# Dilated attention, bounded path: per-head double buffering of the exponent tables, separate probability buffers, and a new staging plan for the output-projection weights

A Trainium2 kernel in Tile, reviewed for correctness before it was run.

## The reference

~~~python
import math
import jax, jax.numpy as jnp
from jax import lax
import numpy as np
D_MODEL = 1024
BATCH = 1
SEQ = 1024
DEPTH = 1
HEAD_DIM = 64
N_HEADS_A = 8
N_KV_A = 2
GQA_GROUP = N_HEADS_A // N_KV_A
N_HEADS_B = 8
WIDTH_A = N_HEADS_A * HEAD_DIM
WIDTH_B = N_HEADS_B * HEAD_DIM
KV_WIDTH_A = N_KV_A * HEAD_DIM
IN_WIDTH = WIDTH_A + 2 * KV_WIDTH_A + 3 * WIDTH_B
D_FF = 2816
CONV_WIDTH = 3
GRID_W = 64
ROPE_THETA = 10000.0
ROPE_AXIS_DIM = HEAD_DIM // 2
Q_BLOCK = 128
DIL_BLOCK = 64
DILATED_PATTERNS = ((128, 1), (512, 4), (2048, 16))
NORM_EPS = 1e-6
NEG_INF = -1e30
kernel_name = "hybrid_gqa_axialrope_dilated_alibi_convffn"
def rms_norm(x, g):
    xf = x.astype(jnp.float32)
    y = xf * lax.rsqrt(jnp.mean(xf * xf, axis=-1, keepdims=True) + NORM_EPS)
    return (y * g.astype(jnp.float32)).astype(x.dtype)
def axial_rope_tables(seq_len):
    rows = seq_len // GRID_W
    row = jnp.repeat(jnp.arange(rows, dtype=jnp.float32), GRID_W)
    col = jnp.tile(jnp.arange(GRID_W, dtype=jnp.float32), rows)
    inv = ROPE_THETA ** (-jnp.arange(0, ROPE_AXIS_DIM, 2, dtype=jnp.float32) / ROPE_AXIS_DIM)
    ang_r = row[:, None] * inv[None, :]
    ang_c = col[:, None] * inv[None, :]
    return jnp.cos(ang_r), jnp.sin(ang_r), jnp.cos(ang_c), jnp.sin(ang_c)
def _rotate(u, c, s):
    half = u.shape[-1] // 2
    u1, u2 = u[..., :half], u[..., half:]
    c = c[:, None, :]
    s = s[:, None, :]
    return jnp.concatenate([u1 * c - u2 * s, u2 * c + u1 * s], axis=-1)
def apply_axial_rope(x, tables):
    cos_r, sin_r, cos_c, sin_c = tables
    xf = x.astype(jnp.float32)
    out = jnp.concatenate([_rotate(xf[..., :ROPE_AXIS_DIM], cos_r, sin_r),
                           _rotate(xf[..., ROPE_AXIS_DIM:], cos_c, sin_c)], axis=-1)
    return out.astype(x.dtype)
def global_gqa_attention(q, k, v):
    b, s = q.shape[0], q.shape[1]
    nb = s // Q_BLOCK
    qg = q.reshape(b, nb, Q_BLOCK, N_KV_A, GQA_GROUP, HEAD_DIM).transpose(1, 0, 2, 3, 4, 5)
    scale = HEAD_DIM ** -0.5
    def block(qb):
        sc = jnp.einsum('bqkgd,bskd->bkgqs', qb, k, preferred_element_type=jnp.float32) * scale
        p = jax.nn.softmax(sc, axis=-1)
        return jnp.einsum('bkgqs,bskd->bqkgd', p.astype(v.dtype), v)
    o = lax.map(block, qg)
    return o.transpose(1, 0, 2, 3, 4, 5).reshape(b, s, WIDTH_A)
def alibi_slopes(n_heads):
    return 2.0 ** (-8.0 * jnp.arange(1, n_heads + 1, dtype=jnp.float32) / n_heads)
def dilated_window_attention(q, k, v, window, dilation, slopes):
    b, s, h, hd = q.shape
    d = dilation
    n_side = (window // 2) // d
    L = s // d
    nb = -(-L // DIL_BLOCK)
    Lp = nb * DIL_BLOCK
    def strided(a):
        return a.reshape(b, L, d, h, hd).transpose(0, 2, 1, 3, 4)
    qs = jnp.pad(strided(q), ((0, 0), (0, 0), (0, Lp - L), (0, 0), (0, 0)))
    qb = qs.reshape(b, d, nb, DIL_BLOCK, h, hd)
    def banded(a):
        ap = jnp.pad(strided(a), ((0, 0), (0, 0), (DIL_BLOCK, Lp - L + DIL_BLOCK), (0, 0), (0, 0)))
        ap = ap.reshape(b, d, nb + 2, DIL_BLOCK, h, hd)
        return jnp.concatenate([ap[:, :, :-2], ap[:, :, 1:-1], ap[:, :, 2:]], axis=3)
    kw = banded(k)
    vw = banded(v)
    qi = jnp.arange(DIL_BLOCK)[:, None]
    kj = jnp.arange(3 * DIL_BLOCK)[None, :]
    off = kj - DIL_BLOCK - qi
    key_idx = jnp.arange(nb)[:, None, None] * DIL_BLOCK - DIL_BLOCK + kj[None]
    valid = (jnp.abs(off) <= n_side)[None] & (key_idx >= 0) & (key_idx < L)
    dist = (jnp.abs(off) * d).astype(jnp.float32)
    bias = jnp.where(valid[:, None], -slopes[None, :, None, None] * dist[None, None],
                     NEG_INF)
    sc = jnp.einsum('brnqhd,brnkhd->brnhqk', qb, kw, preferred_element_type=jnp.float32)
    sc = sc * (hd ** -0.5) + bias[None, None]
    lse = jax.nn.logsumexp(sc, axis=-1)
    p = jnp.exp(sc - lse[..., None])
    o = jnp.einsum('brnhqk,brnkhd->brnqhd', p.astype(v.dtype), vw)
    o = o.reshape(b, d, Lp, h, hd)[:, :, :L].transpose(0, 2, 1, 3, 4).reshape(b, s, h, hd)
    lse = lse.transpose(0, 1, 2, 4, 3).reshape(b, d, Lp, h)[:, :, :L]
    lse = lse.transpose(0, 2, 1, 3).reshape(b, s, h)
    return o, lse
def dilated_mixture_attention(q, k, v):
    slopes = alibi_slopes(N_HEADS_B)
    outs, lses = [], []
    for window, dilation in DILATED_PATTERNS:
        o, lse = dilated_window_attention(q, k, v, window, dilation, slopes)
        outs.append(o)
        lses.append(lse)
    w = jax.nn.softmax(jnp.stack(lses, axis=0), axis=0)
    o = jnp.sum(w[..., None].astype(q.dtype) * jnp.stack(outs, axis=0), axis=0)
    return o.reshape(q.shape[0], q.shape[1], WIDTH_B)
def conv_ffn(h, w_up, conv_w, conv_b, w_down):
    u = h @ w_up
    c = u.shape[-1]
    u = lax.conv_general_dilated(u, conv_w[:, None, :].astype(u.dtype), window_strides=(1,),
                                 padding=((CONV_WIDTH // 2, CONV_WIDTH // 2),),
                                 dimension_numbers=('NWC', 'WIO', 'NWC'),
                                 feature_group_count=c) + conv_b
    gate, val = u[..., :D_FF], u[..., D_FF:]
    return (jax.nn.gelu(gate) * val) @ w_down
def setup_inputs(seed: int = 0) -> dict:
    key = jax.random.key(seed)
    ks = jax.random.split(key, 16)
    f32 = jnp.float32
    def gain(k, n):
        return 1.0 + 0.05 * jax.random.normal(k, (n,), f32)
    return {
        "x": jax.random.normal(ks[0], (BATCH, SEQ, D_MODEL), f32),
        "norm1_g": gain(ks[1], D_MODEL),
        "w_in": jax.random.normal(ks[2], (D_MODEL, IN_WIDTH), f32) * D_MODEL ** -0.5,
        "qa_norm_g": gain(ks[3], HEAD_DIM),
        "ka_norm_g": gain(ks[4], HEAD_DIM),
        "qb_norm_g": gain(ks[5], HEAD_DIM),
        "kb_norm_g": gain(ks[6], HEAD_DIM),
        "outa_norm_g": gain(ks[7], WIDTH_A),
        "outb_norm_g": gain(ks[8], WIDTH_B),
        "w_out": jax.random.normal(ks[9], (WIDTH_A + WIDTH_B, D_MODEL), f32) * (WIDTH_A + WIDTH_B) ** -0.5,
        "norm2_g": gain(ks[10], D_MODEL),
        "w_up": jax.random.normal(ks[11], (D_MODEL, 2 * D_FF), f32) * D_MODEL ** -0.5,
        "conv_w": jax.random.normal(ks[12], (CONV_WIDTH, 2 * D_FF), f32) * CONV_WIDTH ** -0.5,
        "conv_b": 0.02 * jax.random.normal(ks[13], (2 * D_FF,), f32),
        "w_down": jax.random.normal(ks[14], (D_FF, D_MODEL), f32) * D_FF ** -0.5,
    }
def reference(x, norm1_g, w_in, qa_norm_g, ka_norm_g, qb_norm_g, kb_norm_g,
              outa_norm_g, outb_norm_g, w_out, norm2_g, w_up, conv_w, conv_b, w_down):
    b, s, _ = x.shape
    tables = axial_rope_tables(s)
    for _layer in range(DEPTH):
        hn = rms_norm(x, norm1_g)
        proj = hn @ w_in
        o1 = WIDTH_A
        o2 = o1 + KV_WIDTH_A
        o3 = o2 + KV_WIDTH_A
        o4 = o3 + WIDTH_B
        o5 = o4 + WIDTH_B
        qa = proj[..., :o1].reshape(b, s, N_HEADS_A, HEAD_DIM)
        ka = proj[..., o1:o2].reshape(b, s, N_KV_A, HEAD_DIM)
        va = proj[..., o2:o3].reshape(b, s, N_KV_A, HEAD_DIM)
        qb = proj[..., o3:o4].reshape(b, s, N_HEADS_B, HEAD_DIM)
        kb = proj[..., o4:o5].reshape(b, s, N_HEADS_B, HEAD_DIM)
        vb = proj[..., o5:].reshape(b, s, N_HEADS_B, HEAD_DIM)
        qa = apply_axial_rope(rms_norm(qa, qa_norm_g), tables)
        ka = apply_axial_rope(rms_norm(ka, ka_norm_g), tables)
        out_a = global_gqa_attention(qa, ka, va)
        out_b = dilated_mixture_attention(rms_norm(qb, qb_norm_g), rms_norm(kb, kb_norm_g), vb)
        mixed = jnp.concatenate([rms_norm(out_a, outa_norm_g), rms_norm(out_b, outb_norm_g)], axis=-1)
        x = x + mixed @ w_out
        x = x + conv_ffn(rms_norm(x, norm2_g), w_up, conv_w, conv_b, w_down)
    return x
_drawn_inputs = setup_inputs
def setup_inputs(seed=0):
    import zlib
    import numpy as np
    out = dict(_drawn_inputs(seed))
    spreads = {}
    factors = {'conv_b': 4.717}
    for name, (base, spread) in spreads.items():
        noise = np.random.default_rng([zlib.crc32(name.encode()), seed]).standard_normal(out[name].shape)
        drawn = base * np.exp(spread * noise) if base else spread * noise
        out[name] = __import__('jax').numpy.asarray(drawn.astype(out[name].dtype))
    for name, factor in factors.items():
        out[name] = (out[name] * factor).astype(out[name].dtype)
    return out
~~~

## The kernel before

This version passed the check below.

Parts that the change does not touch are left out, as marked.

~~~python
from contextlib import ExitStack
import numpy as np
import concourse.bass as bass
import concourse.bacc as _bacc
import concourse.tile as _tile
from concourse import mybir
from concourse._compat import with_exitstack
from concourse.bass_utils import run_bass_kernel_spmd as _run
F32 = mybir.dt.float32
F32R = mybir.dt.float32r
BF = mybir.dt.bfloat16
AF = mybir.ActivationFunctionType
OP = mybir.AluOpType
AX = mybir.AxisListType
S = 1024
D = 1024
HD = 64
FF = 2816
NBLK = FF // 128
NPAIR = NBLK
EPS = 1e-6
NEG = -1e30
PATTERNS = ((128, 1), (512, 4), (2048, 16))
O_IDF = 0
O_GA = 128
O_GB = 384
O_OG = 448
O_CW = 512
O_SM = 688
O_QAB = 832
O_F = O_QAB + 8192
NF = O_F + 9240
O_LIM = O_F + 9232
LIMIT = 256.0
R_XT = 0
R_K2A = 16384
R_KHA = R_K2A + 2048
R_W = R_KHA + 6144
R_IDR = R_W + 10240
NR = R_IDR + 128
# ... lines 41 to 44 left out
SM_MC = O_SM + 24
SM_T = O_SM + 40
R_A = {1: 0, 7: 4096, 6: 8192, 4: 12288, 5: 16384, 2: 20480, 3: 24576}
R_WR = 28672
R_KNA = 2048
F_TMP = O_F
F_UA = O_F + 1024
F_WA = (O_F + 2048, O_F + 4096)
F_WC = O_F + 6144
F_JNK = O_F + 4096
F_CST = O_F + 4608
F_KVT = O_F + 5120
F_KSQ = O_F + 4096
F_ROPE = O_F + 8192
R_QD = R_XT
R_QLN = R_XT + 1024
R_Q2A = R_XT + 2048
R_QLA = R_XT + 3072
R_PH = R_XT + 4096
R_PL = R_XT + 6144
R_VB = R_XT + 8192
R_QLB = (R_XT + 1024, R_XT + 10240)
R_KN = R_XT + 12288
R_VA = R_XT + 9248
R_PHB = (R_PH, R_PH + 1024, R_XT + 1024)
R_PLB = (R_PL, R_PL + 1024, R_XT + 3072)
F_PB = (O_F, O_F + 2560)
F_OT = O_F + 1024
R_SET = (R_W, R_K2A)
R_TAB = (R_XT + 13312, R_XT + 14464)
F_P = O_F
F_OS = O_F + 1536
F_VA = O_F + 2560
F_TMX = (O_F + 3616, O_F + 4960)
F_KN = (O_F + 6304, O_F + 6816)
F_VBN = O_F + 7328
F_JK2 = (O_F + 7840, O_F + 8056)
F_VCN = O_F + 8192
F_CNT = O_F + 8720
F_TEE = (O_F + 7840, O_F + 8752)
F_PD = (O_F, O_F + 4640)
F_VCB = O_F + 8224
R_JK3 = R_XT + 13312
R_WO = [R_W + 8192, R_K2A + 6144, R_W, R_W + 2048, R_W + 4096, R_K2A, R_K2A + 2048, R_K2A + 4096]
F_X = O_F
F_G2 = O_F + 3584
F_HN = O_F + 4608
F_JK3 = O_F + 7840
F_WOR = [O_F + o for o in (4960, 4960, 2560, 3616, 6304, 4960, 2560, 6304)]
R_T2 = R_W
R_T3 = R_K2A
R_T4 = R_W + 4096
R_OP = [R_W + 8192, R_W + 9216, R_K2A + 6144, R_K2A + 7168, R_K2A + 4096, R_K2A + 5120]
F_UR = [O_F + 5632, O_F + 6656, O_F + 7680, O_F + 2560]
F_S = [O_QAB + 3072, O_QAB + 3584, O_F + 2048]
F_TA = [O_QAB, O_QAB, O_QAB, O_QAB + 2560]
F_TD = [O_QAB + 512 * i for i in (1, 2, 3, 4)]
F_U2 = O_QAB + 2560
F_U = [O_QAB + 1024 * i for i in (4, 6, 5, 7)]
F_ACC = [O_QAB, O_QAB + 1024, O_F, O_F + 1024, O_F + 3584, O_F + 4608]
R_D = [o + 2048 * i for o in (R_T2, R_T3, R_T4) for i in range(2)]
F_DR = F_UR
F_D2 = F_S
F_T = [O_QAB + 4096 + 512 * i for i in range(8)] + [O_F + 512 * i for i in range(3)]
C_11 = [O_F + 3584 + 512 * i for i in range(4)]
C_22 = [O_QAB + 512 * i for i in range(4)]
C_12 = [O_QAB + 2048, O_QAB + 2560, O_F + 1536, O_F + 8704]
@with_exitstack
def tile_encoder_layer(ctx, tc, x, w_in, gains, outg, norm1_g, norm2_g, w_out, w_up, conv_w, conv_b,
                       w_down, ident, rope, tmx, tbc, cnt, tee, out):
    nc = tc.nc
    pool = ctx.enter_context(tc.tile_pool(name="arena", bufs=1))
    pspool = ctx.enter_context(tc.tile_pool(name="psum", bufs=1, space=bass.MemoryType.PSUM))
    dpool = ctx.enter_context(tc.tile_pool(name="scratch", bufs=1, space=bass.MemoryType.DRAM))
    bigf = pool.tile([128, NF], F32, name="bigf")
    bigr = pool.tile([128, NR], F32R, name="bigr")
    PS = pspool.tile([128, 4096], F32, name="ps")
    kscr = dpool.tile([8, S, HD], F32, name="kscr")
    vscr = dpool.tile([8, S, HD], F32, name="vscr")
    kvscr = dpool.tile([8, 128, 256], F32, name="kvscr")
    rscr = dpool.tile([8, 128, D], F32, name="rscr")
    gscr = dpool.tile([NBLK // 2, 128, 3584], F32, name="gscr")
    def emit(bounded):
# ... lines 128 to 184 left out
        INW = 2304
# ... lines 186 to 227 left out
        def kv_proj(tt):
            for k in range(8):
                a = a_op(((1, 2), (3, 4))[tt // 4][k // 4], tt % 4) + 128 * (k % 4)
                w = R_A[7] + 2048 * (k // 4) + 256 * (k % 4)
                o = bank(kv_bank(tt), 256)
                mm(o, r(a, 128), r(w, 256), start=(k == 0), stop=False)
                mm(o, r(a, 128), r(w + 1024, 256), start=False, stop=False)
                mm(o, r(a + 512, 128), r(w, 256), start=False, stop=(k == 7))
        def rot(dst, qn, nh, tab):
            for half in range(2):
# ... lines 238 to 337 left out
        def in_product(m, ts=range(4)):
            c, n = prods[m]
            w = w_op(m)
            for t in ts:
                a = a_op(n, t)
                o = PS[:, in_group(m) + 256 * t:in_group(m) + 256 * t + 256]
                for k in range(4):
                    ah, al = r(a + 128 * k, 128), r(a + 512 + 128 * k, 128)
                    wh, wl = r(w + 256 * k, 256), r(w + 1024 + 256 * k, 256)
                    mm(o, ah, wh, start=(k == 0 and t % 2 == 0 and n != 2), stop=False, skip_group_check=True)
                    mm(o, ah, wl, start=False, stop=False, skip_group_check=True)
                    mm(o, al, wh, start=False, stop=(k == 3), skip_group_check=True)
        def c_at(c, t0, u):
            return qab(t0 if c else 4 - t0) + 512 * (c % 2) + 256 * u
        def in_out(m):
            c, n = prods[m]
            g, ua = pp(in_group(m), [256, 4], [1, 256]), fp(F_OS if c == 3 else F_UA, [256, 4], [1, 256])
            c11, c12, c21, c22 = [fp(c_at(c, t, u), [1024, 4], [1, 256]) for t in (0, 4) for u in range(2)]
            add = lambda eng, o, i0, i1: eng.tensor_tensor(o, i0, i1, op=OP.add)
            fin = lambda t0, u: later.append((c, t0, u))
            if n == 1:
                act(ua, g, AF.Copy)
# ... lines 360 to 368 left out
            elif n == 6:
                add(vec, ua, g, ua)
                for o, eng in ((c22, vec), (c12, vec if c else gp), (c21, vec if c else gp)):
                    if c == 3:
                        last_sums.append(lambda o=o: add(vec, o, o, ua))
                    else:
                        add(eng, o, o, ua)
# ... lines 376 to 385 left out
        def done(c, t0, u, late=None):
            kind = chunks[c][1]
            o = c_at(c, t0, u)
            rows = lambda dst, t: dst[4 * u:4 * u + 4, 128 * t:128 * t + 128, :].rearrange("h p d -> p h d")
            def v_out():
                for t in range(t0, t0 + 4):
# ... lines 392 to 440 left out
            if kind == "qa":
                return [square, root, norm, table] + [lambda i=i: turn(i) for i in range(4)] + [cos, add]
            if kind == "kb":
                return [square, root, norm, k_out]
            fac = F_KN[1] + 192 + 16 * late
            tick = lambda dst, now: vec.tensor_copy(f(dst, 1), now)
            def square_at(now):
                tick(so, now)
# ... lines 449 to 534 left out
        def a_prep(g):
# ... lines 536 to 558 left out
            if bounded:
                return [nat, first]
            return [nat, first] + [lambda i=i: mx(i) for i in range(4)] + [last]
        def a_main(g, prep, tail, late, plan, late_plan):
            if bounded:
# ... lines 564 to 569 left out
            def pv(kt):
                for i in range(4):
                    mm(bank(ob, 65, 66 * i), f(slots[kt] + 128 * i, 128), f(F_VA + 132 * kt + 66 * kv, 65),
                       start=(kt == 0 and i == 0), stop=(kt == 7), skip_group_check=True)
            for kt in range(8):
                st = (2, 3, 0, 1)[kt % 4] if bounded else 2 + kt % 2
                mm(bank(st), r(R_K2A + 1024 * kv + 128 * kt, 128), r(q2, 512), start=True, stop=False)
                mm(bank(st), r(R_KHA + 1024 * kv + 128 * kt, 128), r(q2 if bounded else ql, 512), start=False, stop=True)
                slots[kt] = p_slots()[0]
                act(f(slots[kt], 512), bank(st), AF.Exp)
                take(prep, plan[kt])
                take(late, late_plan[kt])
# ... lines 582 to 587 left out
                if kt >= 2:
                    pv(kt - 2)
            return [lambda: pv(6), lambda: pv(7), lambda: o_norm(ob, 66, qab(b) + 256 * kv, ([64, 4], [1, 64]))]
        pairs = [1]
        def a_main_bounded(g, prep, tail, late, plan, late_plan):
# ... lines 593 to 611 left out
            for j in range(4):
                st = 2 * (j % 2)
                for u in range(2):
                    kt = 2 * j + u
                    mm(bank(st + u), r(R_K2A + 1024 * kv + 128 * kt, 128), r(q2, 512), start=True, stop=False)
                    mm(bank(st + u), r(R_KHA + 1024 * kv + 128 * kt, 128), r(q2, 512), start=False, stop=True)
                n = pairs[0]
                pairs[0] += 1
                p, ph, pl = F_PB[n % 2], R_PHB[n % 3], R_PLB[n % 3]
                slots[j] = ph, pl
                act(f(p, 1024), bank(st, 1024), AF.Exp)
                if j == 1:
                    vec.tensor_copy(r(ph, 1024), f(p, 1024))
# ... lines 625 to 635 left out
                if step:
                    step()
                if j > 1:
                    pv(j - 2)
            return [lambda: pv(2), last, None, o_turn]
        def o_norm(t, step, dst, dims):
            rec = f(SM_T + 88 + 8 * (t % 2), 4)
            vec.reciprocal(rec, pp(512 * t + 64, [step, 4]))
            vec.tensor_tensor(fp(dst, *dims), pp(512 * t, [step, 4], [1, 64]), rec[:, :, None].to_broadcast([128, 4, 64]),
                              op=OP.mult)
        def nat_rows(h, t):
            return t[h].rearrange("(t p) d -> p t d", p=128)
        def load_k(h):
            dma(fp(F_KN[h % 2], [64, 8], [1, 64]), nat_rows(h, kscr))
        def load_vc(h):
            dma(fp(F_VCB if bounded else F_VCN, [66, 8], [1, 64]), nat_rows(h, vscr))
        def load_v(h):
            for rr in range(4):
                src = bass.AP(tensor=vscr.tensor, offset=vscr.offset + (S * h + 256 * rr) * HD,
                              ap=[[HD, 32], [32 * HD, 8], [1, HD]])
                dma(fp(F_VBN, [64, 8], [1, 64])[32 * rr:32 * rr + 32], src)
        def load_tmx(h):
            if not bounded:
                dma(f(F_TMX[h % 2], 1344), tmx[h])
        def load_tee(h, part):
            if bounded and h < 8:
                dma(f(F_TEE[part], 384), tee[h][:, 384 * part:384 * part + 384])
        def load_tabs(h):
            if bounded:
                return
            gp.dma_start(r(R_TAB[h % 2], 768), tbc[h])
        def v_split(dst, src):
            v3 = fp(src, [64, 8], [1, 64])
            act(rp(dst, [132, 8], [1, 64]), v3, AF.Copy)
            gp.tensor_tensor(rp(dst + 66, [132, 8], [1, 64]), v3, rfp(dst, [132, 8], [1, 64]), op=OP.subtract)
        def sets(h):
            return [R_SET[h % 2] + 1024 * i for i in range(6)]
        def b_split_q(h):
            q_pair(O_QAB + 512 + 64 * h, 1024, gp, 8, 0)
        def b_split_k(h):
            k3 = fp(F_KN[h % 2], [64, 8], [1, 64])
            act(rp(R_KN + 64, [128, 8], [1, 64]), k3, AF.Copy)
            gp.tensor_tensor(rp(R_KN, [128, 8], [1, 64]), k3, rfp(R_KN + 64, [128, 8], [1, 64]), op=OP.subtract)
            if h < 6:
                load_k(h + 2)
        def b_split(h):
            if bounded:
                b_split_q(h)
                return b_split_k(h)
            k3 = fp(F_KN[h % 2], [64, 8], [1, 64])
            act(rp(R_KN, [128, 8], [1, 64]), k3, AF.Copy)
            gp.tensor_tensor(rp(R_KN + 64, [128, 8], [1, 64]), k3, rfp(R_KN, [128, 8], [1, 64]), op=OP.subtract)
            q_nat(O_QAB + 512 + 64 * h, 1024, gp, 8, 0, R_QLB[h % 2])
            if h < 6:
                load_k(h + 2)
        def b_prep(h):
            k2n, k2c, khn, khc, q2c, qlc = sets(h)
            def trk(hf):
# ... lines 694 to 696 left out
                nat = pp(512 * t, [256, 2], [32, 8], [1, 32])
                to = lambda o: rp(o + 64 * hf, [32, 2], [128, 8], [1, 32])
                act(r(k2c + 512 * hf, 512), bank(t), AF.Copy)
                act(to(k2n), nat, AF.Copy)
# ... lines 701 to 736 left out
            L = lambda fn, a: (lambda: fn(a))
# ... lines 738 to 746 left out
        def b_s(h, s):
            k2n, k2c, khn, khc, q2c, qlc = sets(h)
            tab = R_TAB[h % 2]
            st = 2 + s % 2
            bias = lambda o, rhs, first: mm(o, r(R_IDR, 128), rhs, start=first, stop=False, skip_group_check=True)
            if s < 4:
                n0 = [win(2 * s), win(2 * s + 1)]
                at = [tab + n0[u] - 32 * (2 * s + u) + 32 for u in range(2)]
                if at[0] == at[1]:
                    bias(bank(st), rp(at[0], [0, 2], [96, 4], [1, 64]), True)
                else:
                    for u in range(2):
                        bias(bank(st, 256, 256 * u), rp(at[u], [96, 4], [1, 64]), u == 0)
                for u in range(2):
                    j = 2 * s + u
                    o = bank(st, 256, 256 * u)
                    mm(o, r(k2n + 128 * j, 128), rp(q2c + n0[u], [256, 4], [1, 64]), start=False, stop=False,
                       skip_group_check=True)
                    mm(o, r(khn + 128 * j, 128), rp(qlc + n0[u], [256, 4], [1, 64]), start=False, stop=True,
                       skip_group_check=True)
            else:
                rr = s - 4
                bias(bank(st), rp(tab + 384, [128, 2], [1, 256]), True)
                for u in range(2):
                    kc = 256 * rr + 128 * (1 - u)
                    o = bank(st, 256, 256 * u)
                    mm(o, r(k2c + kc, 128), r(q2c + 256 * rr, 256), start=False, stop=False, skip_group_check=True)
                    mm(o, r(khc + kc, 128), r(qlc + 256 * rr, 256), start=False, stop=True, skip_group_check=True)
            p, ph, pl = b_slots[h, s] = p_slots()
            act(bank(st), bank(st), AF.Exp)
            if s < 4:
                act(r(ph, 512), bank(st), AF.Copy)
                vec.tensor_tensor(r(pl, 512), bank(st), rf(ph, 512), op=OP.subtract)
            else:
                vec.tensor_tensor(heads(f(p, 512), 2), heads(bank(st), 2), fp(F_CNT, [128, 2], [1, 256]), op=OP.mult)
        def fine(i):
            return i % 2 == 0
        def b_s_bounded(h, i):
            k2n, k2c, khn, khc, q2c, _ = sets(h)
            st = 2 * (i % 2)
            for v in range(4):
                o = bank(st + v // 2, 256, 256 * (v % 2))
                if fine(i):
                    j = 2 * i + v
                    ks, q = [k + 128 * j for k in (k2n, khn)], rp(q2c + 32 * j - 16, [256, 4], [1, 64])
                else:
                    rr = i - 1 + v // 2
                    ks, q = [k + 256 * rr + 128 * (1 - v % 2) for k in (k2c, khc)], r(q2c + 256 * rr, 256)
                for n, k in enumerate(ks):
                    mm(o, r(k, 128), q, start=(v % 2 == 0 and n == 0), stop=(n == 1), skip_group_check=True)
            act(bank(st, 1024), bank(st, 1024), AF.Exp)
        def b_p_bounded(i):
            ta, tb = F_TEE
            st, p = 2 * (i % 2), F_PD[i % 2]
            if not fine(i):
                vec.tensor_tensor(fp(p, [512, 2], [256, 2], [1, 256]), pp(512 * st, [512, 2], [256, 2], [1, 256]),
                                  fp(tb, [0, 2], [128, 2], [1, 256]), op=OP.mult)
                return
            ph, pl = R_PH + 512 * i, R_PL + 512 * i
            vec.tensor_tensor(fp(p, [256, 4], [64, 4], [1, 64]), pp(512 * st, [256, 4], [64, 4], [1, 64]),
                              fp(ta + 16, [0, 4], [96, 4], [1, 64]), op=OP.mult)
            vec.tensor_copy(r(ph, 1024), f(p, 1024))
            vec.tensor_tensor(r(pl, 1024), f(p, 1024), rf(ph, 1024), op=OP.subtract)
        def b_pv_bounded(h, i):
            if fine(i):
                ph, pl = R_PH + 512 * i, R_PL + 512 * i
                for u in range(4):
                    j = 2 * i + u
                    lo = 32 * j - 16
                    for hf in range(2):
                        a, e = max(lo, 128 * hf), min(lo + 64, 128 * hf + 128)
                        if a < e:
                            for n, (v, p) in enumerate(((0, ph), (66, ph), (0, pl))):
                                mm(pp(512 * (6 + hf) + a - 128 * hf, [128, 4], [1, e - a])[0:66], r(R_VB + 132 * j + v, 66),
                                   rp(p + 256 * u + a - lo, [64, 4], [1, e - a]), start=(j == 3 * hf and n == 0),
                                   stop=False, skip_group_check=True)
            else:
                for v in range(4):
                    rr = i - 1 + v // 2
                    for hf in range(2):
                        mm(bank(6 + hf, 128, 128 * rr)[0:65], f(F_VCB + 66 * (2 * rr + 1 - v % 2), 65),
                           f(F_PD[1] + 256 * v + 128 * hf, 128), start=False, stop=False, skip_group_check=True)
            if i == 3:
                act(f(F_OS, 512)[0:65], bank(6)[0:65], AF.Copy)
                vec.tensor_copy(f(F_OS + 512, 512)[0:65], bank(7)[0:65])
        def b_pv(h, s):
            p32, ph, pl = b_slots.pop((h, s))
            for u in range(2):
                if s < 4:
                    j = 2 * s + u
                    n0 = win(j)
                    for hf in range(2):
                        a, e = max(n0, 128 * hf), min(n0 + 64, 128 * hf + 128)
                        if a < e:
                            for v, p in ((0, ph), (66, ph), (0, pl)):
                                mm(pp(512 * (6 + hf) + a - 128 * hf, [128, 4], [1, e - a])[0:66], r(R_VB + 132 * j + v, 66),
                                   rp(p + 256 * u + a - n0, [64, 4], [1, e - a]),
                                   start=((j, v, p) == ((0, 3)[hf], 0, ph)), stop=False, skip_group_check=True)
                else:
                    rr = s - 4
                    mm(bank(6 + rr // 2, 256, 256 * (rr % 2))[0:65], f(F_VCN + 66 * (2 * rr + 1 - u), 65),
                       f(p32 + 256 * u, 256), start=(rr % 2 == 0 and u == 0), stop=False, skip_group_check=True)
            if s in (2, 3):
                act(fp(F_OS + 128 * (s - 2), [256, 4], [1, 128])[0:65], heads(bank(4 + s), 4)[0:65], AF.Copy)
            if s in (5, 7):
                hf = (s - 5) // 2
                o = f(F_OS + 512 * hf, 512)
                vec.tensor_tensor(o[0:65], bank(6 + hf)[0:65], o[0:65], op=OP.add)
        def b_out(h, hf):
            t = next_tr()
            for i in range(4):
                nc.tensor.transpose(bank(t, 65, 128 * i), f(F_OS + 512 * hf + 128 * i, 128)[0:65], f(O_IDF, 65)[0:65])
            if bounded:
                o_norm(t, 128, qab(hf) + 512 + 64 * h, ([2048, 4], [1, 64]))
            else:
                o_norm(t, 128, qab(4 * hf) + 512 + 64 * h, ([1024, 4], [1, 64]))
        def wor(k):
            return O_F + (4640, 4640, 2560, 3616, 5664, 6688, 2560, 0)[k] if bounded else F_WOR[k]
        def wo_load(k):
            dma(f(wor(k), 1024), w_out[128 * k:128 * k + 128, :])
        def wo_split(k):
            wo_high(k)
            wo_low(k)
        def wo_high(k, now=None):
            if now is not None:
                vec.tensor_copy(r(R_WO[k], 1), now)
            act(r(R_WO[k], 1024), f(wor(k), 1024), AF.Copy, scale=f(O_OG + k, 1))
        def wo_low(k, now=None):
            if now is not None:
                vec.tensor_copy(r(R_WO[k] + 1024, 1), now)
            vec.scalar_tensor_tensor(r(R_WO[k] + 1024, 1024), f(wor(k), 1024), f(O_OG + k, 1), rf(R_WO[k], 1024),
                                     op0=OP.mult, op1=OP.subtract)
        def seq(i):
            return (0, 4, 1, 5, 2, 3, 6, 7)[i]
        def xs(i):
            return xt((0, 1, 2, 3, 4, 6, 5, 7)[i])
        def x_load(i):
            dma(f(F_X + 1024 * (i % 2), 1024), perm_rows(x, seq(i), D))
        def mix_t(i):
            return SM_T + 16 * (i % 3)
        def mix_sq(i, u):
            junk = r(R_JK3, 512) if bounded and i < 2 and u == 0 else f(F_JK3, 256).bitcast(BF)
            act(junk, f(qab(seq(i)) + 512 * u, 512), AF.Square, accum_out=f(mix_t(i) + u, 1))
        def mix_norm(i):
# ... lines 891 to 904 left out
        def proj_out(i, u, hf):
            b = pj(i, hf)
            for k in range(4 * u, 4 * u + 4):
# ... lines 908 to 910 left out
                wl = r(R_WO[k] + 1024 + 512 * hf, 512)
                mm(bank(b), xh, wh, start=(k == 0), stop=False)
                mm(bank(b), xh, wl, start=False, stop=False)
                mm(bank(b), xl, wh, start=False, stop=(k == 7))
        def hn(i):
            return F_X if i == 7 else F_HN
# ... lines 917 to 961 left out
        for c, v in ((64, 1.0), (130, 0.0)):
            fills.append(lambda g, o=R_VB + c, v=v: fill(rp(o, [132, 8], [1, 2]), 8, 2, v, g))
        if not bounded:
            fills.append(lambda g: fill(rp(R_QLB[1] + 64, [128, 8], [1, 64]), 8, 64, 0.0, g))
        for i in range(4):
            fills.append(lambda g, o=R_SET[0] + 2048 + 512 * i: vec.tensor_scalar(
                r(o, 512)[64:128], f(g, 64)[64:128][:, None, :].to_broadcast([64, 8, 64]), 0.0, 0.0 if bounded else -1.0,
                op0=OP.mult, op1=OP.add))
        def take(prep, n):
            for _ in range(n):
                if prep:
                    p = prep.pop(0)
                    if p:
                        p()
        prep = [None if bounded else lambda: fill(rp(R_QLN + 64, [128, 8], [1, 64]), 8, 64, 0.0, eng=act)] + a_prep(0)
        for i in range(4):
            kv_proj(i)
# ... lines 979 to 1074 left out
        turns = done(*deferred[1], 0)[3:]
        spread = {(1, 2): [lambda now: vec.tensor_copy(f(F_KN[0], 1), now)] + [lambda now, t=t: t() for t in turns[:3]],
                  (1, 4): [lambda now, t=t: t() for t in turns[3:5]], (1, 7): [lambda now, t=t: t() for t in turns[5:]]}
        if bounded:
            def hold(o, now):
# ... lines 1080 to 1089 left out
            spread = {(1, 2): run(last_sums[:1], F_OS), (1, 4): run(last_sums[1:2], F_OS), (1, 6): run(last_sums[2:], F_OS),
                      (2, 2): [lambda now: vec.tensor_copy(f(F_KN[0], 1), now)] + run(first[:5]),
                      (3, 0): run(first[5:6], F_KN[0]), (3, 3): run(first[6:], F_OS),
                      (3, 6): [lambda now: vec.tensor_copy(f(F_KN[0], 1), now)] + run(turns[:5]),
                      (4, 5): run(turns[5:6], F_KN[0]), (5, 0): run(turns[6:], F_OS)}
        for i, d in enumerate(deferred[2:]):
# ... lines 1096 to 1098 left out
            if i == 3:
                spread[9, 3] = [root_at]
                spread[9, 7] = [refine_at]
            spread[10 + i, 0] = [norm_at, lambda now, gain=gain: gain()]
        for k, (g0, kt) in enumerate(((6, 4), (8, 4))):
            spread[g0, kt] = [lambda now, k=k: wo_high(k, now)]
            spread[g0 + 1, 0] = [lambda now, k=k: wo_low(k, now)]
        load_v(0)
        load_tmx(0)
# ... lines 1108 to 1111 left out
        for g in range(16):
            prep += a_prep(g + 1) if g < 15 else []
            if g == 14:
                prep += [lambda: b_split(0)] + sum(sum(b_prep(0), []), [])
            plan = {14: (0, 1, 0, 1, 0, 1, 1, 1), 15: (1, 1, 1, 1, 1, 1, 1, 1)}.get(g, (0, 1, 0, 0, 1, 0, 0, 0)) if bounded else {14: (1, 1, 1, 1, 1, 2, 2, 2), 15: (2, 2, 2, 2, 1, 1, 1, 1)}.get(
                g, (1, 1, 1, 1, 1, 1, 1, 0))
            tail = a_main(g, prep, tail, late, plan, (0, 2, 2, 2, 1, 1, 1, 1))
            if g == 7:
                if not bounded:
                    dma(f(F_CNT, 384), cnt)
                gp.memset(fp(F_VCB + 64 if bounded else F_VCN + 64, [66, 8]), 1.0)
                load_vc(0)
            if g in (4, 7):
                wo_load(g // 7)
            if g == 9:
                load_tee(0, 0)
                load_tee(0, 1)
                load_tmx(1)
            if g == 11:
                load_k(0)
            if g == 13:
                load_k(1)
            if g == 5:
                v_split(R_VB, F_VBN)
                load_v(1)
            if g > 3 and fills:
                fills.pop(0)(qab((g - 1) // 2) + 256 * ((g - 1) % 2))
        if not bounded:
            for t in tail:
                t()
        take(prep, 99)
        if not bounded:
            first, steps_of = b_prep(1)
            take(sum(first, []), 3)
        wo_early = {(5, 0): [(wo_load, 2)], (6, 0): [(wo_load, 3), (wo_load, 4)], (7, 2 * bounded): [(wo_load, 5)],
                    (7, 1): [(wo_split, 2), (wo_load, 6)], (7, 3): [(wo_split, 3)], (7, 5): [(wo_split, 4), (wo_load, 7)]}
        if bounded:
            tied = lambda k: wo_low(k, f(F_PD[1], 1))
            wo_early.update({(7, 1): [(wo_high, 2)], (7, 3): [(tied, 2), (wo_high, 3), (wo_load, 6)],
                             (7, 5): [(wo_high, 4)], (7, 7): [(wo_load, 7), (tied, 3), (tied, 4)]})
        def mixer_out_early(h, s):
            for fn, k in wo_early.get((h, s), []):
                fn(k)
            if h != 7:
                return
            if s in (0, 2):
                mix_tr(s // 2, 0)
            if s in (1, 3):
                mix_sq(s // 2, 0)
            if s == (7 if bounded else 4):
                dma(f(F_G2, 1024), bcast(norm2_g, 1024))
            if s == 7:
                proj_out(0, 0, 0)
                proj_out(0, 0, 1)
        def dilated():
            preps = {}
            def step(h, k):
                if h > 7:
                    return
                if h not in preps:
                    (q0,), (k0, k1), ((q1,), _, _, _, _, _, _, _) = *b_prep(h)[0], b_prep(h)[1]
                    preps[h] = {"q0": q0, "q1": q1, "k0": k0, "k1": k1,
                                "split_q": lambda: b_split_q(h), "split_k": lambda: b_split_k(h)}
                preps[h][k]()
            for n in range(32 + 3):
                h, i = divmod(n, 4)
                if n < 32:
                    b_s_bounded(h, i)
                for t in tail[:1]:
                    if t:
                        t()
                tail[:] = tail[1:]
                h1, i1 = divmod(n - 6, 4)
                if h1 >= 0 and i1 == 0:
                    b_out(h1, 0)
                    b_out(h1, 1)
                h1, i1 = divmod(n - 2, 4)
                if 0 <= n - 2 < 32:
                    b_pv_bounded(h1, i1)
                    if i1 == 2 and h1 < 7:
                        v_split(R_VB, F_VBN)
                        if h1 < 6:
                            load_v(h1 + 2)
                    if i1 == 3 and h1 < 7:
                        load_vc(h1 + 1)
                if n < 32:
                    b_p_bounded(i)
                    if i > 1:
                        load_tee(h + 1, i - 2)
                    if n == 0:
                        step(1, "k0")
                    for a, k in (((1, "k1"),), ((1, "q0"), (2, "split_k")), ((1, "q1"), (2, "split_q")), ((2, "k0"),))[i]:
                        step(h + a, k)
                    for s in (2 * i, 2 * i + 1):
                        mixer_out_early(h, s)
                if n == 32:
                    act(f(SM_T + 96, 1), bank(3, 1), AF.Sqrt, scale=0.0)
        def dilated_general(steps_of):
            lag = 2
            for gs in range(64 + lag + 1):
                h, s = divmod(gs, 8)
                if gs < 64:
                    b_s(h, s)
                if s == 4:
                    load_tee(h + 1, 0)
                if s == 0 and h:
                    load_tee(h, 1)
                if h < 7:
                    take(steps_of[s], 2)
                if s > 5 and h < 6:
                    if s == 6:
                        first, steps_next = b_prep(h + 2)
                    take(first[s - 6], 2)
                if s == 7 and h < 6:
                    steps_of = steps_next
# ... lines 1227 to 1283 left out
        def product(m):
# ... lines 1285 to 1289 left out
            for k in range(4):
# ... lines 1291 to 1293 left out
                tl = rp(base + low + 128 * k, [stride, 4], [1, 128])
                mm(bank(b), wh, th, start=(k == 0 and n in (1, 5, 6, 7)), stop=False, skip_group_check=True)
                mm(bank(b), wh, tl, start=False, stop=False, skip_group_check=True)
                mm(bank(b), wl, th, start=False, stop=(k == 3), skip_group_check=True)
            ua, ub = F_U[2 * (j % 2)], F_U[2 * (j % 2) + 1]
            add = lambda o, i0, i1: vec.tensor_tensor(f(o, 512), i0, i1, op=OP.add)
            p1 = ua + 512 * (j < 2)
            if n == 1:
# ... lines 1302 to 1331 left out
        def gate_sums(j):
            e, o = acc(j, 0), acc(j, 1)
            s1, s3 = acc(j - 1, 0), acc(j - 1, 1)
            t = lambda d, a, b, op: gp.tensor_tensor(f(d, 512), f(a, 512), f(b, 512), op=op)
            g = gscr[j // 2]
            put = gp.dma_start if j == NPAIR - 1 else dma
# ... lines 1338 to 1354 left out
        NQ = NBLK // 2
# ... lines 1356 to 1369 left out
        def d_prep(m):
# ... lines 1371 to 1373 left out
            o, d, t = F_DR[m % 4], R_D[m % 6], F_T[q]
            sub = lambda out, i0, i1: vec.tensor_tensor(f(out, 512), f(i0, 512), f(i1, 512), op=OP.subtract)
            if n == 5:
                sub(t, o, F_D2[q % 3])
# ... lines 1378 to 1394 left out
        def down(m):
            n, q = steps[m]
            d = R_D[m % 6]
            for t in range(4):
                o = bank(t + 4 * (n in (5, 3, 2)))
                ah, al = r(d + 512 + 128 * t, 128), r(d + 1536 + 128 * t, 128)
                mm(o, ah, r(d, 512), start=(q == 0 and n in (1, 5, 2)), stop=False, skip_group_check=True)
                mm(o, ah, r(d + 1024, 512), start=False, stop=False, skip_group_check=True)
                mm(o, al, r(d, 512), start=False, stop=(q == NQ - 1), skip_group_check=True)
                if n == 4 and q == NQ - 1:
                    out_add(C_12, t, t, 4 + t, 0)
        def behind(n, q):
            if q < 4:
                if n == 5:
                    out_add(C_11, q, q)
                elif n == 6:
                    out_add(C_22, q, 4 + q)
                elif n == 3:
                    out_add(C_12, q, q)
                elif n == 7:
                    out_add(C_12, q, 4 + q, q, 1)
                elif n == 2:
                    out_add(C_22, q, q, 4 + q, 1)
                elif n == 4:
                    out_add(C_11, q, 4 + q, q, 0)
            elif 4 < q < 9:
                t = q - 5
                if n == 1:
                    x_rows(C_11, t, t, 0)
                elif n == 5:
                    x_rows(C_22, t, 4 + t, 1)
                elif n == 6:
                    x_rows(C_12, t, t, 1)
                elif n == 2:
                    x_rows(C_12, t, 4 + t, 0)
        for k in range(5, 8):
            if bounded:
                wo_high(k, f(F_PD[1], 1))
                wo_low(k)
            else:
                wo_split(k)
        x_load(0)
        x_load(1)
        for i in range(2):
            mix_sq(i, 1)
            mix_norm(i)
        mix_tr(0, 1)
        wu_load(0)
        for i in range(8):
            if i < 7:
                proj_out(i + 1, 0, 0)
                mix_tr(i + 1, 1)
                proj_out(i + 1, 0, 1)
            if i == 6:
                wu_load(1)
                for m in range(4):
                    wu_prep(m)
                for q in range(2):
                    t_split(2, q, vec)
            if 0 < i < 7:
                h2_b(i - 1, 0)
            proj_out(i, 1, 0)
            if 0 < i < 7:
                h2_b(i - 1, 1)
# ... lines 1459 to 1532 left out
    with tc.If(limit > int(np.float32(LIMIT).view(np.int32)), preferred_fallthrough_block=True, label="general"):
        emit(False)
def _tables():
    ln = {0: np.float32(NEG), 1: np.float32(0.0), 2: np.float32(np.log(2.0)), 3: np.float32(np.log(3.0))}
# ... lines 1537 to 1553 left out
    d = (4 * (m - 32) + rr)[None, :] - tok[:, None]
    tb = bias(d, ((d % 4 != 0) & (np.abs(d) <= 64)).astype(np.int64))
    d = 4 * (np.arange(384)[None, :] - 128 - p[:, None])
    cnt = count(d).astype(np.float32)
    tbc = np.concatenate([tb, bias(d, np.minimum(count(d), 1))], axis=2)
    q = np.arange(8)[None, :]
    t = (4 * (128 * (q % 2) + p[:, None]) + q // 2).astype(np.float32)
# ... lines 1561 to 1565 left out
    with np.errstate(under="ignore"):
        tee = np.exp(tbc.astype(np.float64)) * np.concatenate([np.ones_like(cnt), np.maximum(cnt, 1)], axis=1)
    return np.eye(128, dtype=np.float32), rope.reshape(128, 1024), tmx, tbc, cnt, tee.astype(np.float32)
def kernel(x, norm1_g, w_in, qa_norm_g, ka_norm_g, qb_norm_g, kb_norm_g, outa_norm_g, outb_norm_g,
           w_out, norm2_g, w_up, conv_w, conv_b, w_down):
    a = lambda v: np.ascontiguousarray(np.asarray(v))
    ident, rope, tmx, tbc, cnt, tee = _tables()
    arrays = {
        "x": a(x).reshape(S, D), "w_in": a(w_in),
# ... lines 1575 to 1577 left out
        "conv_w": a(conv_w).reshape(132, 128), "conv_b": a(conv_b).reshape(44, 128), "w_down": a(w_down),
        "ident": ident, "rope": rope, "tmx": tmx, "tbc": tbc, "cnt": cnt, "tee": tee,
    }
    nc = _bacc.Bacc("TRN2", target_bir_lowering=False, num_devices=1)
    aps = {k: nc.dram_tensor(k, v.shape, mybir.dt.from_np(v.dtype), kind="ExternalInput").ap()
           for k, v in arrays.items()}
    out = nc.dram_tensor("out_0_dram", (S, D), F32, kind="ExternalOutput").ap()
# ... lines 1585 to 1589 left out
~~~

## The change

The bounded dilated phase kept one pair of exponent tables and refilled it between heads, so each head's first multiplication waited on a late load. The change gives even and odd heads their own table pair, so that the next head's tables load during the first two steps of the current head. It gives the two dense steps of a head separate probability buffers. The `w_out` staging slots and load times move to areas that are free under the new layout.

~~~diff
--- before.py
+++ after.py
@@ -80,10 +80,10 @@
 F_VBN = O_F + 7328
 F_JK2 = (O_F + 7840, O_F + 8056)
 F_VCN = O_F + 8192
 F_CNT = O_F + 8720
-F_TEE = (O_F + 7840, O_F + 8752)
-F_PD = (O_F, O_F + 4640)
+F_TEE = ((O_F + 5664, O_F + 8752), (O_F + 7840, O_F + 1024))
+F_PD = (O_F, O_F + 4640, O_F, O_F + 2560)
 F_VCB = O_F + 8224
 R_JK3 = R_XT + 13312
 R_WO = [R_W + 8192, R_K2A + 6144, R_W, R_W + 2048, R_W + 4096, R_K2A, R_K2A + 2048, R_K2A + 4096]
 F_X = O_F
@@ -658,9 +658,9 @@
             if not bounded:
                 dma(f(F_TMX[h % 2], 1344), tmx[h])
         def load_tee(h, part):
             if bounded and h < 8:
-                dma(f(F_TEE[part], 384), tee[h][:, 384 * part:384 * part + 384])
+                dma(f(F_TEE[h % 2][part], 384), tee[h][:, 384 * part:384 * part + 384])
         def load_tabs(h):
             if bounded:
                 return
             gp.dma_start(r(R_TAB[h % 2], 768), tbc[h])
@@ -794,11 +794,11 @@
                     ks, q = [k + 256 * rr + 128 * (1 - v % 2) for k in (k2c, khc)], r(q2c + 256 * rr, 256)
                 for n, k in enumerate(ks):
                     mm(o, r(k, 128), q, start=(v % 2 == 0 and n == 0), stop=(n == 1), skip_group_check=True)
             act(bank(st, 1024), bank(st, 1024), AF.Exp)
-        def b_p_bounded(i):
-            ta, tb = F_TEE
-            st, p = 2 * (i % 2), F_PD[i % 2]
+        def b_p_bounded(h, i):
+            ta, tb = F_TEE[h % 2]
+            st, p = 2 * (i % 2), F_PD[i]
             if not fine(i):
                 vec.tensor_tensor(fp(p, [512, 2], [256, 2], [1, 256]), pp(512 * st, [512, 2], [256, 2], [1, 256]),
                                   fp(tb, [0, 2], [128, 2], [1, 256]), op=OP.mult)
                 return
@@ -824,9 +824,9 @@
                 for v in range(4):
                     rr = i - 1 + v // 2
                     for hf in range(2):
                         mm(bank(6 + hf, 128, 128 * rr)[0:65], f(F_VCB + 66 * (2 * rr + 1 - v % 2), 65),
-                           f(F_PD[1] + 256 * v + 128 * hf, 128), start=False, stop=False, skip_group_check=True)
+                           f(F_PD[i] + 256 * v + 128 * hf, 128), start=False, stop=False, skip_group_check=True)
             if i == 3:
                 act(f(F_OS, 512)[0:65], bank(6)[0:65], AF.Copy)
                 vec.tensor_copy(f(F_OS + 512, 512)[0:65], bank(7)[0:65])
         def b_pv(h, s):
@@ -860,9 +860,9 @@
                 o_norm(t, 128, qab(hf) + 512 + 64 * h, ([2048, 4], [1, 64]))
             else:
                 o_norm(t, 128, qab(4 * hf) + 512 + 64 * h, ([1024, 4], [1, 64]))
         def wor(k):
-            return O_F + (4640, 4640, 2560, 3616, 5664, 6688, 2560, 0)[k] if bounded else F_WOR[k]
+            return O_F + (4640, 4640, 3616, 5664, 6688, 4640, 5664, 0)[k] if bounded else F_WOR[k]
         def wo_load(k):
             dma(f(wor(k), 1024), w_out[128 * k:128 * k + 128, :])
         def wo_split(k):
             wo_high(k)
@@ -1142,14 +1142,15 @@
         take(prep, 99)
         if not bounded:
             first, steps_of = b_prep(1)
             take(sum(first, []), 3)
-        wo_early = {(5, 0): [(wo_load, 2)], (6, 0): [(wo_load, 3), (wo_load, 4)], (7, 2 * bounded): [(wo_load, 5)],
+        wo_early = {(5, 0): [(wo_load, 2)], (6, 0): [(wo_load, 3), (wo_load, 4)], (7, 0): [(wo_load, 5)],
                     (7, 1): [(wo_split, 2), (wo_load, 6)], (7, 3): [(wo_split, 3)], (7, 5): [(wo_split, 4), (wo_load, 7)]}
         if bounded:
-            tied = lambda k: wo_low(k, f(F_PD[1], 1))
-            wo_early.update({(7, 1): [(wo_high, 2)], (7, 3): [(tied, 2), (wo_high, 3), (wo_load, 6)],
-                             (7, 5): [(wo_high, 4)], (7, 7): [(wo_load, 7), (tied, 3), (tied, 4)]})
+            tied = lambda k: wo_low(k, f(F_PD[k - 1], 1))
+            wo_early = {(5, 0): [(wo_load, 2)], (6, 5): [(wo_load, 3)], (7, 1): [(wo_load, 4), (wo_high, 2)],
+                        (7, 3): [(tied, 2), (wo_high, 3)], (7, 5): [(tied, 3), (wo_load, 6), (wo_high, 4)],
+                        (7, 7): [(wo_load, 7), (wo_load, 5), (tied, 4)]}
         def mixer_out_early(h, s):
             for fn, k in wo_early.get((h, s), []):
                 fn(k)
             if h != 7:
@@ -1194,11 +1195,11 @@
                             load_v(h1 + 2)
                     if i1 == 3 and h1 < 7:
                         load_vc(h1 + 1)
                 if n < 32:
-                    b_p_bounded(i)
-                    if i > 1:
-                        load_tee(h + 1, i - 2)
+                    b_p_bounded(h, i)
+                    if i < 2:
+                        load_tee(h + 1, i)
                     if n == 0:
                         step(1, "k0")
                     for a, k in (((1, "k1"),), ((1, "q0"), (2, "split_k")), ((1, "q1"), (2, "split_q")), ((2, "k0"),))[i]:
                         step(h + a, k)
@@ -1428,9 +1429,9 @@
                 elif n == 2:
                     x_rows(C_12, t, 4 + t, 0)
         for k in range(5, 8):
             if bounded:
-                wo_high(k, f(F_PD[1], 1))
+                wo_high(k, f(F_PD[3], 1))
                 wo_low(k)
             else:
                 wo_split(k)
         x_load(0)
~~~

## The check

The check is the build for the chip, then a run in the instruction-level simulator with its race detector on. The run must end, and the outputs must be finite and agree with the reference within bounds. The ways it can end:

A. it passes
B. a data race: two accesses to the same memory (SBUF, PSUM or DRAM) that nothing orders, a PSUM bank conflict among them
C. a semaphore race: a wait that different increments can meet, or an increment or clear that is not ordered with a wait and can change what the wait sees
D. deadlock or hang: instructions wait on each other for ever, whether the build finds the cycle, the simulator stops, or the run times out
E. NaN or inf turns up in an output or on the way
F. wrong values: finite, but they differ from the reference by more than the check allows
G. a read of memory that was never written or still holds another tile's data, or an access out of bounds
H. the build refuses the kernel: no space, an operand or instruction that the hardware rules do not allow, or a check of the builder such as low-precision accumulation
I. the chip stops the program with an error

## The review, before the run

The buffers that the change moves are hand-placed offsets inside one `bigf` tile. Tile orders overlapping accesses in program order, so the likely fault is a live range overwritten in that order. Offsets below are relative to `O_F`.

**Probability buffers.**
- `F_PD` is now 0, 4640, 0, 2560, each 1024 wide. `b_p_bounded(h, i)` writes `F_PD[i]`, and for the dense steps `b_pv_bounded` reads `F_PD[i]` two steps later.
- Slot 3 (2560..3584) meets `F_PB[1]`, whose reads for group 15 precede n=3. It ends where `F_G2` begins. Safe.

**Weight staging.**
- k=2 at 3616..4640 is loaded at (5,0). `wo_high` reads it at (7,1) and `tied` at (7,3), before `F_G2` loads at (7,7).
- k=3 at 5664..6688 loads at (6,5), after `b_p_bounded(6, 2)`, the last reader of the even fine table. `F_KN[0]` is free by then.
- k=4 at 6688..7712 loads at (7,1). It overlaps `F_VBN`, but the last `v_split(R_VB, F_VBN)` is earlier in the same n=28.
- k=6 reuses k=3's slot after `(tied, 3)` in the same list.
- k=5 takes 4640 at (7,7), after `b_pv_bounded(7, 1)` earlier in n=31.
- k=7 takes 0..1024 after step 2 of head 7.
- The `tied` sources `F_PD[k - 1]` have all been written.

**Table reuse between heads.** Head h+1 loads at steps 0 and 1 of head h, into the pair last read at step 3 of head h-1. Indices agree between `load_tee` and `b_p_bounded`. The odd coarse table ends at 1408, below `F_OS` at 1536. The initial loads at g=9 go to 5664 and 8752. The first is new, and no visible line uses it during group attention.

**Entry to the dilated phase: the least trusted place.**
- `F_TEE[1][1]` is `O_F + 1024`, columns 1024..1408. `F_OT = O_F + 1024` is the same address. It sits between `F_PB[0]` (ends 1024) and `F_OS` (starts 1536), which leaves 512 columns.
- The body of `a_main_bounded` is partly hidden. Its return `[lambda: pv(2), last, None, o_turn]` matches a final PV with evacuation to `F_OT`, a gap, then transposes and `o_norm`.
- In the bounded path the tail of group 15 is not drained before `dilated()`. It is consumed by `for t in tail[:1]`: `pv(2)` at n=0, `last` at n=1, nothing at n=2, `o_turn` at n=3.
- At n=1 (h=0, i=1), after `last`, the new `if i < 2: load_tee(h + 1, i)` issues `load_tee(1, 1)` into 1024..1408. `o_turn` then transposes table data for three of the four heads of group 15.
- The old code used 7840 and 8752 and never touched `F_OT`.
- If `o_turn` did the evacuation itself, it would overwrite head 1's coarse table before n=5. Only a tail that writes and fully reads `F_OT` inside `last` would escape.

**What the numbers become.**
- `o_norm` takes its denominator from column 64 of the transpose, which is row 64 of the clobbered area.
- The coarse table at p=64 has d = 4*(c-192). For c < 128, d outside ±256 that is not a multiple of 16 has count 0, so its bias is `NEG` and `tee` is exactly 0. That is about 96 of the first 128 columns. The third block is similar.
- `vec.reciprocal` of 0 gives inf, and numerators that are also 0 give NaN. `mix_sq` sums these into the row norm and they reach the output through the projection and FFN.

**Other classes.**
- Race or semaphore fault: Tile orders the DMA after `last` and before `o_turn`, so the corruption is ordered and deterministic.
- Bounds: the highest table ends at 9136, below `O_LIM` at 9232.
- Build: no new instruction form, shape or dtype.
- General path: `load_tee` is guarded by `bounded`, and its `wo_early` keys evaluate as before.

Chances: A 0.14, B 0.02, C 0.01, D 0.02, E 0.54, F 0.23, G 0.02, H 0.01, I 0.01.

Forecast: E

## The result

The version produced NaN or inf.

~~~text
NonfiniteError: bigf_63 has 15552 nonfinite elements, 47.4609375%
~~~

## The repair

A later version passed the same check. Against the failing version:

~~~diff
--- before.py
+++ after.py
@@ -1191,20 +1191,22 @@
                     b_pv_bounded(h1, i1)
                     if i1 == 2 and h1 < 7:
                         v_split(R_VB, F_VBN)
                         if h1 < 6:
                             load_v(h1 + 2)
                     if i1 == 3 and h1 < 7:
                         load_vc(h1 + 1)
                 if n < 32:
                     b_p_bounded(h, i)
-                    if i < 2:
-                        load_tee(h + 1, i)
+                    if i == 0:
+                        load_tee(h + 1, 0)
+                    if i == (1 if h else 3):
+                        load_tee(h + 1, 1)
                     if n == 0:
                         step(1, "k0")
                     for a, k in (((1, "k1"),), ((1, "q0"), (2, "split_k")), ((1, "q1"), (2, "split_q")), ((2, "k0"),))[i]:
                         step(h + a, k)
                     for s in (2 * i, 2 * i + 1):
                         mixer_out_early(h, s)
                 if n == 32:
                     act(f(SM_T + 96, 1), bank(3, 1), AF.Sqrt, scale=0.0)
         def dilated_general(steps_of):
~~~

## Why

**The fault.** The change put the odd heads' coarse table at `O_F + 1024`, in `F_TEE = ((O_F + 5664, O_F + 8752), (O_F + 7840, O_F + 1024))`. That is the address of `F_OT = O_F + 1024`, the staging area for the last attention group's output. The table covers columns 1024..1408, which is three of the four 128-column head blocks.

**The order of events.** The bounded path enters `dilated()` with group 15's tail still pending: `[lambda: pv(2), last, None, o_turn]`. Each trip pops one entry, so `pv(2)` runs at n=0, `last` at n=1, nothing at n=2 and `o_turn` at n=3.

The bodies of `last` and `o_turn` are left out. The names, the gap and the result fit `last` filling `F_OT` and `o_turn` transposing it into `o_norm`.

Later in trip n=1 (h=0, i=1), the new `if i < 2: load_tee(h + 1, i)` issues `load_tee(1, 1)` into the same columns. At n=3 `o_turn` reads table data. Tile orders the load after the write and before the read, so no race is reported.

**The arithmetic.** The reported 15552 elements are 47.4609375 % of 32768, which is 128 × 256. That is the shape of the multiply in `o_norm`. 15552 / 64 is 243 rows of 64.

`o_norm` divides by row 64 of the staged block. There the table has d = 4·(c − 192); let e = c − 192. Head 1's slope is 0.25, so an entry with a nonzero count is about exp(−|e|) times its count.

- First block, e = −192..−65: every |e| exceeds 64, so only multiples of 4 are unmasked, 32 of 128. The reciprocal of exp(−88) still fits in fp32. That of exp(−92) does not, and the smaller entries are subnormal or 0. Only e = −68..−88 stays finite, 6 columns, so 122 fail.
- Second block, e = −64..63: all finite.
- Third block, e = 64..191: e = 64 and 68..88 are finite, 7 columns, so 121 fail.
- Fourth block, columns 1408..1536: not overwritten.

122 + 121 = 243, and 243 × 64 = 15552, the number in the message.

**The repair.** The working line is `if i == (1 if h else 3): load_tee(h + 1, 1)`. For h=0 it moves the coarse load to n=3. In that trip the tail entry runs before `b_p_bounded` and the load, so `o_turn` has issued its reads first and Tile makes the load wait for them. Head 1 first needs this table at n=5. This cures the overlap, because the write now follows the last read.

The line `if i == 0: load_tee(h + 1, 0)` keeps the fine load where it was. For h ≥ 1 the coarse load stays at step 1, when the attention tail is gone. `F_PD`, `wor`, `wo_early`, `tied` and the table addresses are the same in the passing version. The shared address therefore does harm only together with the early load, and the other four have no part in this failure.

**Not settled.** The reciprocal's own output would be 243 of 512, the same percentage. The message gives the multiply's count, and nothing shown says why the earlier instruction was not the one reported. The bodies of `bias`, `count`, `last` and `o_turn` are inferred from their uses, the reference and the matching count.

## On a chip

Yes, on the code's evidence: the overwrite is ordered by Tile and does not depend on timing, so a chip would also normalise group 15's output from table bytes for three of its four heads. Zeros in the denominator would ruin those rows. Whether the chip would give exactly the same count, with subnormal denominators among them, is not run.

## The review in hindsight

The review found the cause and the letter. The deciding step was to compare the new address with the other names at it: "`F_OT = O_F + 1024` is the same address". It then counted the undrained tail over trips n=0 to n=3 and set the new load at n=1 between `last` and `o_turn`. It also named the alternative in which the fault would vanish, a tail that fully reads `F_OT` inside `last`. The repair, which postpones only head 1's coarse load to n=3, rules that out.

One real flaw is in the arithmetic. "That is about 96 of the first 128 columns" counts only masked entries, and with the third block that gives 192 rows. It left out unmasked entries far from the diagonal, where the slope of head 1 takes exp(−|e|) below the reciprocal's range. With them the count is 243, as the tool reported. The forecast did not depend on this.

The route given through `mix_sq` and the projection is further than needed, since the reported shape already fits `o_norm`'s multiply.

## What to carry to other kernels

When a buffer in a hand-placed arena moves or a load is issued earlier, list every other name at those columns and find the trip of its last read, including work left pending from the phase before. A framework that orders overlapping accesses in program order makes such an overwrite deterministic, so a quiet race detector says nothing about it. The first trip of a new phase deserves its own count: here the load was wrong only for h=0. When a tool gives a count of bad elements, recompute it from the suspected data, because an exact match is strong evidence for the cause.
